# A change to a kernel

A Trainium2 kernel in Tile for eight cores. Each change is traced through the code before it is run; then its result is given, and at the end why.

## The inputs

From the reference program:

~~~python
D_MODEL = 1024
BATCH = 1
SEQ = 1024
DEPTH = 2
MIX_WIDTH = D_MODEL
POOL_WIDTH = D_MODEL // 4
SG_WIDTH = D_MODEL // 4
SB_WIDTH = D_MODEL // 2
POOL_WINDOWS = (2, 4, 8, 16)
N_POOL_GROUPS = len(POOL_WINDOWS)
POOL_GW = POOL_WIDTH // N_POOL_GROUPS
CHUNK = 128
SG_HEADS = 4
SG_HD = SG_WIDTH // SG_HEADS
SB_HD = 64
SB_HEADS = SB_WIDTH // SB_HD
Q_BLOCK = 128
IN_COLS = POOL_WIDTH + 2 * SG_WIDTH + 3 * SB_WIDTH
D_FF = 4 * D_MODEL
EPS = 1e-6
kernel_name = "hybrid_pool_sgmlp_stickbreak_block"
_drawn_inputs = setup_float32
def setup_float32(seed: int = 0) -> dict:
    key = jax.random.key(0)
    ks = jax.random.split(key, 16)
    f32 = jnp.float32
    nrm = lambda k, shape, s: jax.random.normal(k, shape, f32) * s
    return {
        "x": jax.random.normal(ks[0], (BATCH, SEQ, D_MODEL), f32),
        "norm1": 1.0 + nrm(ks[1], (DEPTH, D_MODEL), 0.02),
        "w_in": nrm(ks[2], (DEPTH, D_MODEL, IN_COLS), D_MODEL ** -0.5),
        "pool_w": nrm(ks[3], (DEPTH, N_POOL_GROUPS, POOL_GW, POOL_GW), POOL_GW ** -0.5),
        "pool_scale": 1.0 + nrm(ks[4], (DEPTH, POOL_WIDTH), 0.02),
        "sg_norm": 1.0 + nrm(ks[5], (DEPTH, SG_WIDTH), 0.02),
        "sg_w": nrm(ks[6], (DEPTH, SG_HEADS, CHUNK, CHUNK), 0.5 * CHUNK ** -0.5),
        "sg_b": 1.0 + nrm(ks[7], (DEPTH, SG_HEADS, CHUNK), 0.1),
        "w_out": nrm(ks[8], (DEPTH, MIX_WIDTH, D_MODEL), MIX_WIDTH ** -0.5),
        "norm2": 1.0 + nrm(ks[9], (DEPTH, D_MODEL), 0.02),
        "w_up": nrm(ks[10], (DEPTH, D_MODEL, D_FF), D_MODEL ** -0.5),
        "w_down": nrm(ks[11], (DEPTH, D_FF, D_MODEL), 0.5 * D_FF ** -0.5),
        "final_norm": 1.0 + nrm(ks[12], (D_MODEL,), 0.02),
    }
def setup_float32(seed=0):
    import zlib
    import numpy as np
    out = dict(_drawn_inputs(seed))
    spreads = {}
    factors = {'norm1': 3.154, 'pool_scale': 6.15, 'sg_norm': 8.0, 'norm2': 4.087, 'final_norm': 2.892}
    for name, (base, spread) in spreads.items():
        noise = np.random.default_rng([zlib.crc32(name.encode()), seed]).standard_normal(out[name].shape)
        drawn = base * np.exp(spread * noise) if base else spread * noise
        out[name] = __import__('jax').numpy.asarray(drawn.astype(out[name].dtype))
    for name, factor in factors.items():
        out[name] = (out[name] * factor).astype(out[name].dtype)
    return out
def setup_inputs():
    return {k: jnp.asarray(v).astype(jnp.bfloat16) for k, v in setup_float32(0).items()}
~~~

## The kernel

This version passes the check below. Lines that stand in the diff are not repeated here, as marked.

~~~python
import numpy as np
import ml_dtypes
import concourse.bass as bass
from concourse import mybir
from concourse.masks import make_identity
from contextlib import ExitStack
A = mybir.ActivationFunctionType
O = mybir.AluOpType
BF = mybir.dt.bfloat16
F32 = mybir.dt.float32
I32 = mybir.dt.int32
G = [list(range(8))]
D = 1024
EPS = 1e-6
POOL_W = (2, 4, 8, 16)
RSQRT_MAGIC = 0x5F3759DF
def input_shard_spec():
    c = ("core_a", "core_b", "hbm")
    return {
        "w_up": (None, None, c),
        "w_down": (None, c, None),
        "sg_w": (None, None, "hbm", None),
        "sg_b": (None, None, "hbm"),
    }
def _tables():
    tab = np.zeros((8, 128, 516), np.float32)
    s = np.concatenate([np.arange(64), np.arange(-32, 0)])[:, None]
    t = np.arange(64)[None, :]
    for c in range(8):
        for h in range(2):
            for i, w in enumerate(POOL_W):
                cnt = np.minimum(t + 64 * c + 512 * h + 1, w)
                tab[c, 0:96, 256 * h + 64 * i:256 * h + 64 * i + 64] = ((t - s >= 0) & (t - s < w)) / cnt - (t == s)
        tab[c, :, 512] = c % 2
        tab[c, :, 513] = 1 - c % 2
        tab[c, :, 514] = (np.arange(128) // 64) == c % 2
    return tab.astype(ml_dtypes.bfloat16).reshape(8 * 128, 516)
def kernel(tc, ins, outs):
    nc = tc.nc
    out = outs[0]
    tab_d = nc.inline_tensor(_tables(), name="tab")
    pid = nc.sync.partition_id()
    vpid = nc.vector.partition_id()
    with ExitStack() as st:
        cst = st.enter_context(tc.sbuf_pool(name="cst", bufs=1))
        wp = st.enter_context(tc.sbuf_pool(name="wp", bufs=1))
# ... lines 47 to 53 stand in the diff
        x0 = cst.tile([128, D], BF, name="x0")
        for h in range(2):
            nc.sync.dma_start(out=x0[64 * h:64 * h + 64, :], in_=ins["x"][0][bass.ds(pid * 64 + 512 * h, 64), :])
        vecs = cst.tile([44, 128], BF, name="vecs")
        r0 = 0
        for nm, n in (("norm1", 16), ("norm2", 16), ("pool_scale", 4)):
# ... lines 60 to 92 stand in the diff
        nc.gpsimd.memset(dmask[:], 0.0)
        nc.gpsimd.affine_select(out=dmask[:], in_=dmask[:], compare_op=O.is_ge, fill=-30000.0,
                                base=-1, pattern=[[-1, 128]], channel_multiplier=1)
        zeros = cst.tile([128, 1], BF, name="zeros")
# ... lines 97 to 102 stand in the diff
        p = ps("t", BF)
        for k in range(8):
            nc.tensor.transpose(p[:, 128 * k:128 * k + 128], x0[:, 128 * k:128 * k + 128], ident[:])
        for h in range(2):
            nc.vector.tensor_copy(xT[h][:], p[:].rearrange("p (k t) -> p k t", k=8)[:, :, 64 * h:64 * h + 64])
        p = ps("s", BF)
        nc.tensor.transpose(p[:, 0:44], vecs[:], ident[0:44, 0:44])
        vT = cst.tile([128, 44], F32, name="vT")
        nc.vector.tensor_copy(vT[:], p[:, 0:44])
        g1 = [vT[:, 8 * l:8 * l + 8] for l in range(2)]
        g2 = [vT[:, 16 + 8 * l:24 + 8 * l] for l in range(2)]
        psc = [vT[:, 32 + 2 * l:34 + 2 * l] for l in range(2)]
        gf = vT[:, 36:44]
        par = cst.tile([128, 4], F32, name="par")
        nc.vector.tensor_copy(par[:], tab[:, 512:516])
        gsg, pw, sgb, sgT = [], [], [], []
        def small_params(l):
            t = cst.tile([64, 256], BF, name=f"gsg{l}")
            nc.scalar.dma_start(out=t[:], in_=ins["sg_norm"][l:l + 1, :].broadcast_to([64, 256]))
            gsg.append(t)
            t = cst.tile([128, 2, 128], BF, name=f"pw{l}")
            nc.vector.memset(t[:], 0.0)
            for e in range(2):
                nc.scalar.dma_start(out=t[64 * e:64 * e + 64, :, 64 * e:64 * e + 64],
                                    in_=ins["pool_w"][l].rearrange("(j e) c d -> e c j d", e=2)[e])
            pw.append(t)
            t = cst.tile([128, 2, 64], BF, name=f"sgb{l}")
            for e in range(2):
                nc.scalar.dma_start(out=t[64 * e:64 * e + 64, :, :],
                                    in_=ins["sg_b"][l].rearrange("(j e) t -> e j t", e=2)[e].unsqueeze(0).broadcast_to([64, 2, 64]))
            sgb.append(t)
            raw = cst.tile([64, 4, 128], BF, name=f"sgw{l}", tag="sgw")
            nc.scalar.dma_start(out=raw[:], in_=ins["sg_w"][l].rearrange("h t s -> t h s"))
            cat = cst.tile([64, 4, 128], BF, name=f"sgc{l}", tag="sgc")
            tmp = cst.tile([64, 4, 64], BF, name=f"sgx{l}", tag="sgx")
            nc.vector.tensor_scalar(out=tmp[:], in0=raw[:, :, 0:64], scalar1=par[0:64, 1:2], scalar2=None, op0=O.mult)
            nc.vector.scalar_tensor_tensor(out=cat[:, :, 0:64], in0=raw[:, :, 64:128], scalar=par[0:64, 0:1], in1=tmp[:],
                                           op0=O.mult, op1=O.add)
            nc.vector.tensor_scalar(out=cat[:, :, 64:128], in0=raw[:, :, 0:64], scalar1=par[0:64, 0:1], scalar2=None, op0=O.mult)
            nc.gpsimd.affine_select(out=cat[:, :, 0:64], in_=cat[:, :, 0:64], compare_op=O.is_ge, fill=0.0, base=0,
                                    pattern=[[0, 4], [-1, 64]], channel_multiplier=1)
            p = ps("s", BF)
            for h in range(4):
                nc.tensor.transpose(p[:, 64 * h:64 * h + 64], cat[:, h, :], ident[0:64, 0:64])
            t = cst.tile([128, 4, 64], BF, name=f"sgT{l}")
# ... lines 148 to 284 stand in the diff
                n = (i + 1) * 128
                m = st_[i]
                P = at.tile([128, D + 1], F32, name="P")
# ... lines 288 to 295 stand in the diff
                a = st_[i]
# ... lines 297 to 420 stand in the diff
~~~

## The check

Each version is built for the chip and then run in the instruction-level simulator with its race detector on. The run must end, and the outputs must be finite and agree with the reference within bounds. A version can fail by a data race, a semaphore race, a deadlock, NaN or inf, wrong values, a read of memory that it has not written, or a refusal by the build. The simulator fills memory that was never written with NaN and refuses most reads of bytes that still belong to an earlier tile. Tile gives a tile its slot at its first write; tiles of one tag take their slots in the order in which the code first writes them, while other ready work may be reordered; a deadlock over slots is found when the kernel is built. The race detector takes semaphore waits and drains, with what follows from them, as order. Queue order serves between TensorE's matmuls and transposes, except in the row-tile case below; on another engine it does not order a compute instruction's write after an earlier compute instruction's read, whatever the distance. It also counts as data races, when nothing orders them, two engines on one PSUM bank and 32-partition quadrant, reads included; two matmuls from different row tiles of one tiling mode into one bank and quadrant; and two Pool instructions in which different Q7 cores both read or both write the same 16 partitions, the cores being counted from each operand's start partition. A wait on an engine's compute instruction covers its earlier compute instructions. Most reads of SBUF or PSUM bytes last written under another tensor's name are refused, padding included.

## Change 1, to the kernel above

~~~diff
--- before.py
+++ after.py
@@ -47,7 +47,7 @@
         sb = st.enter_context(tc.sbuf_pool(name="sb", bufs=2))
         at = st.enter_context(tc.sbuf_pool(name="at", bufs=3))
         pp = st.enter_context(tc.psum_pool(name="pp", bufs=1))
-        banks = {"f": 3, "z": 2, "t": 1, "s": 2}
+        banks = {"f": 2, "z": 2, "t": 1, "s": 3}
         def ps(tag, dtype=F32):
             n = 512 if dtype == F32 else 1024
             return pp.tile([128, n], dtype, tag=tag, name="ps_" + tag, bufs=banks[tag])
@@ -60,33 +60,32 @@
             nc.scalar.dma_start(out=vecs[r0:r0 + n, :], in_=ins[nm][:, :].flatten().rearrange("(k p) -> k p", p=128))
             r0 += n
         nc.scalar.dma_start(out=vecs[36:44, :], in_=ins["final_norm"][:].rearrange("(k p) -> k p", p=128))
-        def load_w1(l):
-            w = {}
-            src = ins["w_in"][l].rearrange("(k p) c -> p k c", p=128)
-            for nm, parts in (("q", ((768, 512),)), ("k", ((1280, 512),)), ("v", ((1792, 512),)),
-                              ("va", ((512, 256), (0, 256))), ("u", ((256, 256),))):
-                t = wp.tile([128, 8, sum(n for _, n in parts)], BF, name="w" + nm)
-                o = 0
-                for c0, n in parts:
-                    for k0 in range(0, 8, 4):
-                        nc.sync.dma_start(out=t[:, k0:k0 + 4, o:o + n], in_=src[:, k0:k0 + 4, c0:c0 + n])
-                    o += n
-                w[nm] = t
-            return w
-        def load_w2(l):
-            w = {}
-            for nm, src, kk in (("o", "w_out", 8), ("up", "w_up", 8), ("dn", "w_down", 4)):
-                s = ins[src][l].rearrange("(k p) c -> p k c", p=128)
-                t = wp.tile([128, kk, s.shape[2]], BF, name="w" + nm)
-                step = kk // 4 if nm == "o" else kk // 2
+        SYNC = mybir.DependencyInfo(mybir.DependencyClass.Sync, mybir.DependencyReason.DATA)
+        W = [{}, {}]
+        PARTS = {"q": ("w_in", ((768, 512),), 2), "k": ("w_in", ((1280, 512),), 2), "v": ("w_in", ((1792, 512),), 2),
+                 "va": ("w_in", ((512, 256), (0, 256)), 4), "u": ("w_in", ((256, 256),), 4),
+                 "o": ("w_out", ((0, 1024),), 1), "up": ("w_up", ((0, 512),), 2), "dn": ("w_down", ((0, 1024),), 1)}
+        def load(l, nm, dep=None):
+            src, parts, step = PARTS[nm]
+            s = ins[src][l].rearrange("(k p) c -> p k c", p=128)
+            kk = s.shape[1]
+            t = W[l][nm] = wp.tile([128, kk, sum(n for _, n in parts)], BF, name="w" + nm)
+            o = 0
+            for c0, n in parts:
                 for k0 in range(0, kk, step):
-                    nc.sync.dma_start(out=t[:, k0:k0 + step, :], in_=s[:, k0:k0 + step, :])
-                w[nm] = t
-            return w
-        W = [load_w1(0)]
+                    d = nc.sync.dma_start(out=t[:, k0:k0 + step, o:o + n], in_=s[:, k0:k0 + step, c0:c0 + n])
+                    if last[0] is not None:
+                        tc.add_manual_dep(d.ins, last[0].ins.name, SYNC)
+                    yield
+                o += n
+        def loads(l, names):
+            for nm in names:
+                yield from load(l, nm)
+        last = [None]
+        for _ in loads(0, ("q", "k", "v")):
+            pass
         tab = cst.tile([128, 516], BF, name="tab_s")
         nc.scalar.dma_start(out=tab[:], in_=tab_d[bass.ds(nc.scalar.partition_id() * 128, 128), :])
-        W[0].update(load_w2(0))
         ident = cst.tile([128, 128], BF, name="ident")
         make_identity(nc, ident[:])
         dmask = cst.tile([128, 128], BF, name="dmask")
@@ -97,6 +96,15 @@
         nc.gpsimd.memset(zeros[:], 0.0)
         onesD = cst.tile([128, 128], BF, name="onesD")
         nc.vector.memset(onesD[:], 1.0 / D)
+        eps = []
+        for i, v in enumerate((EPS, EPS - float(ml_dtypes.bfloat16(EPS)))):
+            t = cst.tile([1, 128], BF, name=f"eps{i}")
+            nc.vector.memset(t[:], v)
+            eps.append(t)
+        one = cst.tile([1, 64], BF, name="one")
+        nc.vector.memset(one[:], 1.0)
+        onef = cst.tile([1, 1], F32, name="onef")
+        nc.vector.memset(onef[:], 1.0)
         mhalf = cst.tile([128, 1], F32, name="mhalf")
         nc.vector.memset(mhalf[:], -0.5)
         xT = [cst.tile([128, 8, 64], F32, name=f"xT{h}") for h in range(2)]
@@ -148,137 +156,176 @@
             nc.vector.tensor_copy(t[:].rearrange("p a b -> p (a b)"), p[:, 0:256])
             sgT.append(t)
         S = {}
+        CHAIN, SIDE, FILL = 0, 1, 2
+        def mm(*args, **kw):
+            last[0] = nc.tensor.matmul(*args, **kw)
         def bc(ap, n):
             return ap.unsqueeze(2).broadcast_to([128, 8, n])
-        def norm(H, g, nm, dtype=BF):
+        def pre(H, g, nm):
+            xg = sb.tile([128, 8, 64], BF, name="xg" + nm)
+            nc.vector.tensor_tensor(out=xg[:], in0=xT[H][:], in1=bc(g, 64), op=O.mult)
             sq = sb.tile([128, 8, 64], BF, name="sq")
             nc.scalar.activation(out=sq[:], in_=xT[H][:], func=A.Square)
+            return xg, sq
+        def stats(sq, nm):
             p = ps("s")
             for k in range(8):
-                nc.tensor.matmul(p[:, 0:64], lhsT=onesD[:], rhs=sq[:, k, :], start=(k == 0), stop=(k == 7))
-            xg = sb.tile([128, 8, 64], F32, name="xg")
-            nc.vector.tensor_tensor(out=xg[:], in0=xT[H][:], in1=bc(g, 64), op=O.mult)
-            ms = sb.tile([128, 64], F32, name="ms")
-            nc.vector.tensor_scalar(out=ms[:], in0=p[:, 0:64], scalar1=EPS, scalar2=None, op0=O.add)
-            yi = sb.tile([128, 64], I32, name="yi")
-            nc.vector.tensor_scalar(out=yi[:], in0=ms[:].bitcast(I32), scalar1=1, scalar2=None, op0=O.logical_shift_right)
+                mm(p[:, 0:64], lhsT=onesD[:], rhs=sq[:, k, :], start=(k == 0), stop=False)
+            for i in range(2):
+                mm(p[:, 0:64], lhsT=eps[i][:], rhs=one[:], start=False, stop=(i == 1))
             y = sb.tile([128, 64], F32, name="y")
-            nc.vector.tensor_scalar(out=y[:].bitcast(I32), in0=yi[:], scalar1=-1.0, scalar2=float(RSQRT_MAGIC), op0=O.mult, op1=O.add)
-            for it in range(3):
+            nc.vector.tensor_scalar(out=y[:].bitcast(I32), in0=p[:, 0:64].bitcast(I32), scalar1=-0.5, scalar2=float(RSQRT_MAGIC),
+                                    op0=O.mult, op1=O.add)
+            for it in range(2):
                 a = sb.tile([128, 64], F32, name="nwa")
                 nc.vector.tensor_tensor(out=a[:], in0=y[:], in1=y[:], op=O.mult)
-                nc.vector.scalar_tensor_tensor(out=a[:], in0=a[:], scalar=-0.5, in1=ms[:], op0=O.mult, op1=O.mult)
-                y2 = sb.tile([128, 64], F32, name="nwy")
+                nc.vector.scalar_tensor_tensor(out=a[:], in0=a[:], scalar=-0.5, in1=p[:, 0:64], op0=O.mult, op1=O.mult)
+                y2 = sb.tile([128, 64], F32, name="nwy" + (nm if it else ""))
                 nc.vector.scalar_tensor_tensor(out=y2[:], in0=a[:], scalar=1.5, in1=y[:], op0=O.add, op1=O.mult)
                 y = y2
-            hT = sb.tile([128, 8, 64], dtype, name="hT" + nm, tag="hT1" if nm == "f" else "hT" + nm)
-            nc.vector.tensor_tensor(out=hT[:], in0=xg[:], in1=y[:].unsqueeze(1).broadcast_to([128, 8, 64]), op=O.mult)
-            return hT
+            return y
+        def column(r, nm):
+            p = ps("s")
+            mm(p[0:64, 0:1], lhsT=r[0:1, :], rhs=onef[:], start=True, stop=True)
+            c = sb.tile([64, 1], F32, name="col" + nm)
+            nc.vector.tensor_copy(c[:], p[0:64, 0:1])
+            return c
         def L1(l, H):
             w = W[l]
-            hT = norm(H, g1[l], "1")
+            hT, sq = pre(H, g1[l], "1")
+            yield 0, 0.7, CHAIN
+            r = stats(sq, "1")
             src = sb.tile([64, 3, 8, 64], BF, name="src")
-            p1, p2 = ps("s"), ps("s")
-            for c, nm in enumerate("qkv"):
-                p = (p1, p1, p2)[c]
+            p1 = ps("s")
+            for c, nm in enumerate("qk"):
                 for j in range(4):
-                    o = p[:, 256 * (c % 2) + 64 * j:256 * (c % 2) + 64 * j + 64]
                     for k in range(8):
-                        nc.tensor.matmul(o, lhsT=w[nm][:, k, 128 * j:128 * j + 128], rhs=hT[:, k, :], start=(k == 0), stop=(k == 7))
-                if c == 0:
-                    continue
+                        mm(p1[:, 256 * c + 64 * j:256 * c + 64 * j + 64], lhsT=w[nm][:, k, 128 * j:128 * j + 128], rhs=hT[:, k, :],
+                           start=(k == 0), stop=(k == 7))
+            p2 = ps("s")
+            for j in range(4):
+                for k in range(8):
+                    mm(p2[:, 64 * j:64 * j + 64], lhsT=w["v"][:, k, 128 * j:128 * j + 128], rhs=hT[:, k, :],
+                       start=(k == 0), stop=(k == 7))
+            for p, c0, n in ((p1, 0, 2), (p2, 2, 1)):
                 for e in range(2):
-                    cc = slice(0, 2) if c == 1 else slice(2, 3)
-                    n = 2 if c == 1 else 1
-                    dst = src[:, cc].rearrange("p c (j e) t -> p c j e t", e=2)[:, :, :, e, :]
-                    s = p[64 * e:64 * e + 64, 0:256 * n].rearrange("p (c j t) -> p c j t", c=n, j=4)
-                    (nc.scalar.copy if e else nc.vector.tensor_copy)(dst, s)
-            qkv = sb.tile([64, 3, 8, 64], BF, name=f"qkv{H}", bufs=1)
+                    dst = src[:, c0:c0 + n].rearrange("p c (j e) t -> p (c j) e t", e=2)[:, :, e, :]
+                    nc.vector.tensor_tensor(out=dst, in0=p[64 * e:64 * e + 64, 0:256 * n].rearrange("p (a t) -> p a t", t=64),
+                                            in1=r[64 * e:64 * e + 64, :].unsqueeze(1).broadcast_to([64, 4 * n, 64]), op=O.mult)
+            qkv = sb.tile([64, 3, 8, 64], BF, name=f"qkv{H}", bufs=2 - H)
             with tc.collective(replica_groups=G, shared_outs=[qkv[:]], sems=1, stream=f"s{H}") as cc:
                 n = cc.remote_dma_broadcast_einops(qkv[:], src[:], remote_sem=cc.sems[0], rearrange="R p c S f -> S p c R f")
                 cc.wait_inc(cc.sems[0], n, acquire=[qkv[:]])
+            S["qkv", l, H] = qkv
+            streams.append(Stream(gate(l, H, hT, r), SIDE, now[0]))
+            yield 3.5, 4.5, CHAIN
+        def gelu(t, shape, nm):
+            C3 = 0.044715
+            a = sb.tile(shape, F32, name="ga" + nm, bufs=1)
+            nc.scalar.activation(out=a[:], in_=t[:], func=A.Square)
+            nc.vector.scalar_tensor_tensor(out=a[:], in0=a[:], scalar=1.0 / C3, in1=t[:], op0=O.add, op1=O.mult)
+            nc.scalar.activation(out=a[:], in_=a[:], func=A.Sigmoid, scale=2 * (2 / np.pi) ** 0.5 * C3)
+            z = sb.tile(shape, F32, name="gz" + nm)
+            nc.vector.tensor_tensor(out=z[:], in0=a[:], in1=t[:], op=O.mult)
+            return z
+        def gate(l, H, hT, r):
+            w = W[l]
+            while "u" not in w:
+                yield 0, 0.5, SIDE
+            rc = column(r, "1")
             p = ps("s")
             for k in range(8):
-                nc.tensor.matmul(p[0:64, :], lhsT=hT[:, k, :], rhs=w["va"][:, k, :], start=(k == 0), stop=(k == 7))
-            zv = sb.tile([64, 256], F32, name="zv")
-            nc.scalar.activation(out=zv[:], in_=p[0:64, 0:256], func=A.Gelu_apprx_tanh)
+                mm(p[0:64, :], lhsT=hT[:, k, :], rhs=w["va"][:, k, :], start=(k == 0), stop=(k == 7))
+            zn = sb.tile([64, 256], F32, name="zn", bufs=1)
+            nc.scalar.mul(zn[:], p[0:64, 0:256], rc[:])
             acat = sb.tile([96, 256], BF, name="acat")
             vs = sb.tile([96, 256], BF, name="vs")
-            nc.vector.tensor_copy(acat[0:64, :], p[0:64, 256:512])
-            nc.vector.tensor_copy(vs[64:96, :], p[32:64, 256:512])
-            p = ps("s")
+            nc.scalar.mul(acat[0:64, :], p[0:64, 256:512], rc[:])
+            nc.vector.tensor_copy(vs[64:96, :], acat[32:64, :])
+            pu = ps("s")
             for j in range(2):
                 for k in range(8):
-                    nc.tensor.matmul(p[:, 64 * j:64 * j + 64], lhsT=w["u"][:, k, 128 * j:128 * j + 128], rhs=hT[:, k, :],
-                                     start=(k == 0), stop=(k == 7))
-            uT = sb.tile([128, 2, 64], F32, name="uT")
-            nc.scalar.activation(out=uT[:].rearrange("p a b -> p (a b)"), in_=p[:, 0:128], func=A.Gelu_apprx_tanh)
+                    mm(pu[:, 64 * j:64 * j + 64], lhsT=w["u"][:, k, 128 * j:128 * j + 128], rhs=hT[:, k, :],
+                       start=(k == 0), stop=(k == 7))
+            un = sb.tile([128, 2, 64], F32, name="un", bufs=1)
+            nc.vector.tensor_tensor(out=un[:], in0=pu[:, 0:128].rearrange("p (j t) -> p j t", j=2),
+                                    in1=r[:].unsqueeze(1).broadcast_to([128, 2, 64]), op=O.mult)
+            zv = gelu(zn, [64, 256], "v")
+            uT = gelu(un, [128, 2, 64], "u")
+            yield 3.0, 2.0, SIDE
             ms = sb.tile([64, 1], F32, name="msg")
-            jk = sb.tile([64, 256], F32, name="jk")
+            jk = sb.tile([64, 256], BF, name="jk", bufs=1)
             nc.vector.tensor_tensor_reduce(out=jk[:], in0=zv[:], in1=zv[:], scale=1.0 / 256, scalar=EPS,
                                            op0=O.mult, op1=O.add, accum_out=ms[:])
-            r = sb.tile([64, 1], F32, name="rsg")
-            nc.gpsimd.tensor_tensor(out=r[:], in0=ms[:], in1=mhalf[0:64, :], op=O.pow)
-            nc.vector.scalar_tensor_tensor(out=vs[0:64, :], in0=zv[:], scalar=r[:], in1=gsg[l][:], op0=O.mult, op1=O.mult)
+            rg = sb.tile([64, 1], F32, name="rsg")
+            nc.gpsimd.tensor_tensor(out=rg[:], in0=ms[:], in1=mhalf[0:64, :], op=O.pow)
+            yield 0, 1.0, SIDE
+            nc.vector.scalar_tensor_tensor(out=vs[0:64, :], in0=zv[:], scalar=rg[:], in1=gsg[l][:], op0=O.mult, op1=O.mult)
             vcat = sb.tile([128, 256], BF, name="vcat")
             nc.vector.tensor_copy(vcat[0:64, :], vs[0:64, :])
-            hv = sb.tile([96, 9, 256], BF, name="hv", bufs=1)
+            hv = sb.tile([96, 9, 256], BF, name="hv")
             if H == 0:
                 nc.gpsimd.memset(hv[:, 0, :], 0.0)
             else:
-                nc.vector.tensor_copy(hv[64:96, 0, :], S["hl"][64:96, :])
+                while ("hl", l) not in S:
+                    yield 0, 0.5, SIDE
+                nc.vector.tensor_copy(hv[64:96, 0, :], S["hl", l][64:96, :])
                 nc.gpsimd.memset(hv[0:64, 0, :], 0.0)
-            with tc.collective(replica_groups=G, shared_outs=[hv[:]], sems=1, stream=f"s{H}") as cc:
+            with tc.collective(replica_groups=G, shared_outs=[hv[:]], sems=1, stream=f"g{H}") as cc:
                 n = cc.remote_dma_broadcast_einops(hv[:, 1:9, :], vs[:], remote_sem=cc.sems[0], repeat="R p f -> S p R f")
                 cc.wait_inc(cc.sems[0], n, acquire=[hv[:, 1:9, :]])
+            yield 0, 5.0, SIDE
             nc.vector.tensor_copy(vcat[64:128, :], hv[0:64, bass.ds(vpid, 1), :].rearrange("p a f -> p (a f)"))
             nc.vector.tensor_copy(acat[64:96, :], hv[64:96, bass.ds(vpid, 1), :].rearrange("p a f -> p (a f)"))
             if H == 0:
-                S["hl"] = sb.tile([96, 256], BF, name="hl", bufs=1)
-                nc.vector.tensor_copy(S["hl"][64:96, :], hv[64:96, 8, :])
+                S["hl", l] = sb.tile([96, 256], BF, name="hl", bufs=1)
+                nc.vector.tensor_copy(S["hl", l][64:96, :], hv[64:96, 8, :])
+            yield 0, 0.8, SIDE
             yT = sb.tile([128, 4, 64], BF, name="yT")
             p = ps("s")
+            for g in range(4):
+                mm(p[64 * (g % 2):64 * (g % 2) + 64, 64 * (g // 2):64 * (g // 2) + 64],
+                   lhsT=acat[:, 64 * g:64 * g + 64], rhs=tab[0:96, 256 * H + 64 * g:256 * H + 64 * g + 64],
+                   start=True, stop=True)
+            dT = sb.tile([128, 2, 64], BF, name="dT")
+            nc.vector.tensor_copy(dT[:].rearrange("p a b -> p (a b)"), p[:, 0:128])
+            p = ps("s")
             for h in range(4):
-                nc.tensor.matmul(p[64 * (h % 2):64 * (h % 2) + 64, 64 * (h // 2):64 * (h // 2) + 64],
-                                 lhsT=vcat[:, 64 * h:64 * h + 64], rhs=sgT[l][:, h, :], start=True, stop=True)
-            sv = sb.tile([128, 2, 64], F32, name="sv")
+                mm(p[64 * (h % 2):64 * (h % 2) + 64, 64 * (h // 2):64 * (h // 2) + 64],
+                   lhsT=vcat[:, 64 * h:64 * h + 64], rhs=sgT[l][:, h, :], start=True, stop=True)
+            sv = sb.tile([128, 2, 64], F32, name="sv", bufs=1)
             nc.vector.tensor_tensor(out=sv[:], in0=p[:, 0:128].rearrange("p (j t) -> p j t", j=2), in1=sgb[l][:], op=O.add)
             nc.vector.tensor_tensor(out=yT[:, 2:4, :], in0=sv[:], in1=uT[:], op=O.mult)
-            p = ps("s")
-            for g in range(4):
-                nc.tensor.matmul(p[64 * (g % 2):64 * (g % 2) + 64, 64 * (g // 2):64 * (g // 2) + 64],
-                                 lhsT=acat[:, 64 * g:64 * g + 64], rhs=tab[0:96, 256 * H + 64 * g:256 * H + 64 * g + 64],
-                                 start=True, stop=True)
-            dT = sb.tile([128, 2, 64], BF, name="dT")
-            nc.vector.tensor_copy(dT[:].rearrange("p a b -> p (a b)"), p[:, 0:128])
+            yield 0.6, 0.6, SIDE
             p = ps("s")
             for j in range(2):
-                nc.tensor.matmul(p[:, 64 * j:64 * j + 64], lhsT=pw[l][:, j, :], rhs=dT[:, j, :], start=True, stop=True)
+                mm(p[:, 64 * j:64 * j + 64], lhsT=pw[l][:, j, :], rhs=dT[:, j, :], start=True, stop=True)
             for j in range(2):
                 nc.vector.tensor_scalar(out=yT[:, j, :], in0=p[:, 64 * j:64 * j + 64], scalar1=psc[l][:, j:j + 1],
                                         scalar2=None, op0=O.mult)
-            S["qkv", H], S["yT", H] = qkv, yT
+            S["yT", l, H] = yT
+            yield 0.1, 0, SIDE
         def AT(l, H):
-            qkv = S["qkv", H]
-            p = ps("s", BF)
+            while ("vg", l, 0) not in S and H == 1:
+                yield 0, 0.5, CHAIN
+            qkv = S["qkv", l, H]
+            p = ps("t", BF)
             for b in range(4):
                 nc.tensor.transpose(p[:, 64 * b:64 * b + 64], qkv[:, 2, 2 * b:2 * b + 2, :].rearrange("p a b -> p (a b)"), ident[0:64, 0:64])
-            vg = sb.tile([128, 4, 2, 64], BF, name=f"vg{H}", bufs=1)
-            nc.vector.tensor_copy(vg[:], p[:, 0:256].rearrange("p (b t) -> p b t", b=4).unsqueeze(2).broadcast_to([128, 4, 2, 64]))
-            S["vg", H] = vg
+            vg = sb.tile([128, 4, 2, 64], BF, name=f"vg{H}", bufs=2 - H)
+            S["vg", l, H] = vg
             ys = sb.tile([128, 8, 64], BF, name="ys")
             st_ = {}
             def s1(i):
-                n = (i + 1) * 128
                 m = at.tile([128, D], F32, name="m")
                 q = qkv[:, 0, 2 * (i % 4):2 * (i % 4) + 2, :].rearrange("p a b -> p (a b)")
-                for hh in range(H + 1):
+                for hh in range(H, -1, -1):
                     w_ = 512 if hh < H else 128 * (i % 4 + 1)
                     p = ps("z")
-                    nc.tensor.matmul(p[:, 0:w_], lhsT=q, rhs=S["qkv", hh][:, 1, 0:w_ // 64, :].rearrange("p a b -> p (a b)"),
-                                     start=True, stop=(hh < H))
+                    mm(p[:, 0:w_], lhsT=q, rhs=S["qkv", l, hh][:, 1, 0:w_ // 64, :].rearrange("p a b -> p (a b)"),
+                       start=True, stop=(hh < H))
                     if hh == H:
-                        nc.tensor.matmul(p[:, w_ - 128:w_], lhsT=ident[:], rhs=dmask[:], start=False, stop=True)
+                        mm(p[:, w_ - 128:w_], lhsT=ident[:], rhs=dmask[:], start=False, stop=True)
                     nc.scalar.activation(out=m[:, 512 * hh:512 * hh + w_], in_=p[:, 0:w_], func=A.Sigmoid, scale=-0.125)
                 st_[i] = m
             def s2(i):
@@ -288,8 +335,10 @@
                 nc.gpsimd.memset(P[:, n:n + 1], 1.0)
                 nc.vector.tensor_tensor_scan(out=P[:, 0:n][:, ::-1], data0=m[:, 0:n][:, ::-1], data1=zeros[:].broadcast_to([128, n]),
                                              initial=1.0, op0=O.mult, op1=O.add)
-                a = at.tile([128, D], BF, name="a", bufs=2)
-                nc.gpsimd.tensor_tensor(out=a[:, 0:n], in0=P[:, 1:n + 1], in1=P[:, 0:n], op=O.subtract)
+                a = at.tile([128, D], BF, name="a")
+                c = n // 2
+                nc.gpsimd.tensor_tensor(out=a[:, 0:c], in0=P[:, 1:c + 1], in1=P[:, 0:c], op=O.subtract)
+                nc.vector.tensor_tensor(out=a[:, c:n], in0=P[:, c + 1:n + 1], in1=P[:, c:n], op=O.subtract)
                 st_[i] = a
             def s3(i):
                 n = (i + 1) * 128
@@ -297,124 +346,174 @@
                 p = ps("t", BF)
                 for kb in range(i + 1):
                     nc.tensor.transpose(p[:, 128 * kb:128 * kb + 128], a[:, 128 * kb:128 * kb + 128], ident[:])
-                aT = at.tile([128, D], BF, name="aT", bufs=2)
+                aT = at.tile([128, D], BF, name="aT")
                 nc.scalar.copy(aT[:, 0:n], p[:, 0:n])
+                st_[i] = aT
+            def s4(i):
+                aT = st_[i]
                 p = ps("s")
                 for kb in range(i + 1):
-                    nc.tensor.matmul(p[:, 0:128], lhsT=S["vg", kb // 4][:, kb % 4].rearrange("p a b -> p (a b)"),
-                                     rhs=aT[:, 128 * kb:128 * kb + 128], start=(kb == 0), stop=(kb == i))
+                    mm(p[:, 0:128], lhsT=S["vg", l, kb // 4][:, kb % 4].rearrange("p a b -> p (a b)"),
+                       rhs=aT[:, 128 * kb:128 * kb + 128], start=(kb == 0), stop=(kb == i))
                 j = i % 4
                 nc.vector.tensor_scalar(out=ys[:, 2 * j:2 * j + 2, :].rearrange("p a b -> p (a b)"), in0=p[:, 0:128],
                                         scalar1=par[:, 2:3], scalar2=None, op0=O.mult)
             blocks = [4 * H + j for j in (3, 2, 1, 0)]
-            for step in range(6):
+            for step in range(7):
+                pe = 0.2
                 if step < 4:
                     s1(blocks[step])
-                if 1 <= step < 5:
-                    s2(blocks[step - 1])
-                if 2 <= step:
+                    pe += 0.4 * (1 + H)
+                if step == 0:
+                    nc.vector.tensor_copy(vg[:], p[:, 0:256].rearrange("p (b t) -> p b t", b=4).unsqueeze(2).broadcast_to([128, 4, 2, 64]))
+                if step < 4:
+                    s2(blocks[step])
+                if 3 <= step:
+                    s4(blocks[step - 3])
+                    pe += 0.4
+                if 2 <= step < 6:
                     s3(blocks[step - 2])
-            yg = sb.tile([128, 8, 64], BF, name="yg", bufs=1)
+                    pe += 0.5
+                if step < 6:
+                    yield pe, (1.0, 2.0)[H] if step < 5 else 1.0, CHAIN
+            yg = sb.tile([128, 8, 64], BF, name="yg")
             with tc.collective(replica_groups=G, shared_outs=[yg[:]], sems=1, stream=f"s{H}") as cc:
                 n = cc.remote_dma_broadcast_einops(yg[:], ys[:], remote_sem=cc.sems[0], rearrange="R p S f -> S p R f")
                 cc.wait_inc(cc.sems[0], n, acquire=[yg[:]])
+            S["yg", l, H] = yg
+            yield 0.5, 3.5, CHAIN
+        def L2(l, H):
+            while ("yT", l, H) not in S or "o" not in W[l]:
+                yield 0, 0.3, CHAIN
+            w, yT, yg = W[l], S["yT", l, H], S["yg", l, H]
             yp = sb.tile([128, 4, 64], BF, name="yp")
             v = yg[:].rearrange("p (j e) t -> p j e t", e=2)
             nc.vector.tensor_tensor(out=yp[:], in0=v[:, :, 0, :], in1=v[:, :, 1, :], op=O.add)
-            S["yp", H] = yp
-        def L2(l, H):
-            w = W[l]
-            yT, yp = S["yT", H], S["yp", H]
             p = ps("s")
             for b in range(8):
                 for j in range(8):
                     rhs = yT[:, j, :] if j < 4 else yp[:, j - 4, :]
-                    nc.tensor.matmul(p[:, 64 * b:64 * b + 64], lhsT=w["o"][:, j, 128 * b:128 * b + 128], rhs=rhs,
-                                     start=(j == 0), stop=(j == 7))
+                    mm(p[:, 64 * b:64 * b + 64], lhsT=w["o"][:, j, 128 * b:128 * b + 128], rhs=rhs,
+                       start=(j == 0), stop=(j == 7))
             nc.vector.tensor_tensor(out=xT[H][:], in0=xT[H][:], in1=p[:].rearrange("p (b t) -> p b t", b=8), op=O.add)
-            h2 = norm(H, g2[l], "2")
+            h2, sq = pre(H, g2[l], "2")
             hg = sb.tile([128, 8, 8, 64], BF, name="hg", tag=f"hg{H}", bufs=1)
             with tc.collective(replica_groups=G, shared_outs=[hg[:]], sems=1, stream=f"s{H}") as cc:
                 n = cc.remote_dma_broadcast_einops(hg[:].rearrange("p r k t -> p r (k t)"), h2[:].rearrange("p k t -> p (k t)"),
                                                    remote_sem=cc.sems[0], repeat="R p f -> S p R f")
                 cc.wait_inc(cc.sems[0], n, acquire=[hg[:]])
-            S["hg", H] = hg
-        def FF(l, H):
-            w, hg = W[l], S["hg", H]
+            yield 2.1, 1.6, CHAIN
+            r = stats(sq, "2")
+            r2 = sb.tile([128, 64], F32, name="r2")
+            nc.vector.tensor_tensor(out=r2[:], in0=r[:], in1=r[:], op=O.mult)
+            S["r2", H] = r2
+            yield 0.3, 3.0, FILL
+            w = W[l]
+            while ("ff", l, 0) not in S and H == 1 or "dn" not in w:
+                yield 0, 0.5, FILL
             act = sb.tile([128, 4, 512], BF, name="act")
             for m in range(4):
                 p = ps("f")
                 for k in range(8):
-                    nc.tensor.matmul(p[:].rearrange("p (r t) -> p r t", r=8), lhsT=w["up"][:, k, 128 * m:128 * m + 128],
-                                     rhs=hg[:, :, k, :], start=(k == 0), stop=(k == 7))
+                    mm(p[:].rearrange("p (r t) -> p r t", r=8), lhsT=w["up"][:, k, 128 * m:128 * m + 128],
+                       rhs=hg[:, :, k, :], start=(k == 0), stop=(k == 7))
                 rl = at.tile([128, 512], BF, name="rl", bufs=2)
                 nc.scalar.activation(out=rl[:], in_=p[:], func=A.Relu)
                 nc.vector.tensor_tensor(out=act[:, m, :], in0=rl[:], in1=rl[:], op=O.mult)
-            fs = [sb.tile([128, 8, 4, 64], BF, name=f"fs{c}", tag="fs", bufs=3) for c in range(2)]
-            fr = [sb.tile([128, 8, 256], BF, name=f"fr{c}", bufs=1) for c in range(2)]
-            with tc.collective(replica_groups=G, shared_outs=[fr[0][:], fr[1][:]], sems=2, stream=f"s{H}") as cc:
-                ns = []
-                for c in range(2):
-                    for b in range(4):
-                        p = ps("f")
-                        for k in range(4):
-                            nc.tensor.matmul(p[:], lhsT=w["dn"][:, k, 512 * c + 128 * b:512 * c + 128 * b + 128], rhs=act[:, k, :],
-                                             start=(k == 0), stop=(k == 3))
-                        eng = nc.scalar.copy if b % 2 else nc.vector.tensor_copy
-                        eng(fs[c][:, :, b, :], p[:].rearrange("p (r t) -> p r t", r=8))
-                    ns.append(cc.remote_dma_broadcast_einops(fr[c][:], fs[c][:].rearrange("p s b t -> p s (b t)"),
-                                                             remote_sem=cc.sems[c], rearrange="R p S f -> S p R f"))
-                for c in range(2):
-                    cc.wait_inc(cc.sems[c], ns[c], acquire=[fr[c][:]])
-            S["fr", H] = fr
-        def L3(l, H):
-            fr = S["fr", H]
+                yield 2.1, 0 if m < 3 else 0.9, FILL
+            fr = []
+            for c in range(2):
+                f_ = sb.tile([128, 8, 4, 64], BF, name=f"fs{c}", tag="fs", bufs=3)
+                for b in range(4):
+                    p = ps("f")
+                    for k in range(4):
+                        mm(p[:], lhsT=w["dn"][:, k, 512 * c + 128 * b:512 * c + 128 * b + 128], rhs=act[:, k, :],
+                           start=(k == 0), stop=(k == 3))
+                    eng = nc.scalar.copy if b % 2 else nc.vector.tensor_copy
+                    eng(f_[:, :, b, :], p[:].rearrange("p (r t) -> p r t", r=8))
+                    if b < 3:
+                        yield 1.05, 0, FILL
+                t = sb.tile([128, 8, 256], BF, name=f"fr{c}")
+                with tc.collective(replica_groups=G, shared_outs=[t[:]], sems=1, stream=f"s{H}") as cc:
+                    n = cc.remote_dma_broadcast_einops(t[:], f_[:].rearrange("p s b t -> p s (b t)"),
+                                                       remote_sem=cc.sems[0], rearrange="R p S f -> S p R f")
+                    cc.wait_inc(cc.sems[0], n, acquire=[t[:]])
+                fr.append(t)
+                if c == 0:
+                    yield 1.05, 0, FILL
+            S["ff", l, H] = True
+            yield 1.05, 0, CHAIN
             for c in range(2):
                 p = ps("s")
-                for r in range(8):
-                    nc.tensor.matmul(p[:, 0:256], lhsT=ident[:], rhs=fr[c][:, r, :], start=(r == 0), stop=(r == 7))
+                for q in range(8):
+                    mm(p[:, 0:256], lhsT=ident[:], rhs=fr[c][:, q, :], start=(q == 0), stop=(q == 7))
                 x_ = xT[H][:, 4 * c:4 * c + 4, :]
-                nc.vector.tensor_tensor(out=x_, in0=x_, in1=p[:, 0:256].rearrange("p (b t) -> p b t", b=4), op=O.add)
+                d = sb.tile([128, 4, 64], F32, name="d")
+                nc.vector.tensor_tensor(out=d[:], in0=p[:, 0:256].rearrange("p (b t) -> p b t", b=4),
+                                        in1=r2[:].unsqueeze(1).broadcast_to([128, 4, 64]), op=O.mult)
+                nc.vector.tensor_tensor(out=x_, in0=x_, in1=d[:], op=O.add)
+                yield 1.05, (2.5, 0.8)[c], CHAIN
         def FIN(H):
-            oT = norm(H, gf, "f")
+            xg, sq = pre(H, gf, "1")
+            yield 0, 0.7, CHAIN
+            r = stats(sq, "1")
             p = ps("t", BF)
             for k in range(8):
-                nc.tensor.transpose(p[0:64, 128 * k:128 * k + 128], oT[:, k, :], ident[:])
-            fo = sb.tile([64, D], BF, name="fo", tag="xg")
-            nc.vector.tensor_copy(fo[:], p[0:64, :])
+                nc.tensor.transpose(p[0:64, 128 * k:128 * k + 128], xg[:, k, :], ident[:])
+            yield 0.8, 1.0, CHAIN
+            rc = column(r, "f")
+            fo = sb.tile([64, D], BF, name="fo", tag="fo", bufs=1)
+            nc.vector.tensor_scalar(out=fo[:, 0:512], in0=p[0:64, 0:512], scalar1=rc[:], scalar2=None, op0=O.mult)
+            nc.scalar.mul(fo[:, 512:1024], p[0:64, 512:1024], rc[:])
             cols = ((0, 512), (512, 256), (768, 256))
             fg = [sb.tile([64, 8, 512], BF, name="fg0", tag=f"hg{H}", bufs=1)]
             fg += [at.tile([64, 8, 256], BF, name=f"fg{c}", tag="m") for c in (1, 2)]
-            with tc.collective(replica_groups=G, shared_outs=[t[:] for t in fg], sems=3, stream=f"s{H}") as cc:
-                ns = [cc.remote_dma_broadcast_einops(t[:], fo[:, c0:c0 + n], remote_sem=sem, repeat="R p f -> S p R f")
-                      for t, (c0, n), sem in zip(fg, cols, cc.sems)]
-                for t, n, sem in zip(fg, ns, cc.sems):
-                    cc.wait_inc(sem, n, acquire=[t[:]])
             for t, (c0, n) in zip(fg, cols):
+                with tc.collective(replica_groups=G, shared_outs=[t[:]], sems=1, stream=f"s{H}") as cc:
+                    i = cc.remote_dma_broadcast_einops(t[:], fo[:, c0:c0 + n], remote_sem=cc.sems[0], repeat="R p f -> S p R f")
+                    cc.wait_inc(cc.sems[0], i, acquire=[t[:]])
                 nc.sync.dma_start(out=out[0][512 * H:512 * H + 512, c0:c0 + n].rearrange("(r p) f -> p r f", p=64), in_=t[:])
+            yield 0, 0, CHAIN
+        class Stream:
+            def __init__(self, gen, cls, ready):
+                self.gen, self.cls, self.ready = gen, cls, ready
+        now = [0.0]
+        streams = []
+        queue = []
+        def chain(H):
+            for l in range(2):
+                yield from L1(l, H)
+                if (l, H) == (0, 0):
+                    queue.append(loads(0, ("va", "u", "o", "up", "dn")))
+                if (l, H) == (0, 1):
+                    queue.append(loads(1, ("q", "k", "v", "va", "u", "o")))
+                yield from AT(l, H)
+                yield from L2(l, H)
+                if (l, H) == (0, 1):
+                    queue.append(loads(1, ("up", "dn")))
+            yield from FIN(H)
         small_params(0)
-        L1(0, 0)
-        L1(0, 1)
-        AT(0, 0)
-        L2(0, 0)
-        small_params(1)
-        AT(0, 1)
-        W.append(load_w1(1))
-        FF(0, 0)
-        L2(0, 1)
-        L3(0, 0)
-        L1(1, 0)
-        AT(1, 0)
-        FF(0, 1)
-        W[1].update(load_w2(1))
-        L2(1, 0)
-        L3(0, 1)
-        L1(1, 1)
-        AT(1, 1)
-        FF(1, 0)
-        L2(1, 1)
-        L3(1, 0)
-        FIN(0)
-        FF(1, 1)
-        L3(1, 1)
-        FIN(1)
+        with tc.manual_schedule(engines={mybir.EngineType.PE, mybir.EngineType.Activation, mybir.EngineType.DVE}):
+            streams += [Stream(chain(0), CHAIN, 0.0), Stream(chain(1), CHAIN, 3.0)]
+            loaded = 0.0
+            extra = [(6.0, lambda: small_params(1))]
+            while streams:
+                ready = [s for s in streams if s.ready <= now[0] + 0.05]
+                if not ready:
+                    now[0] = min(s.ready for s in streams)
+                    continue
+                s = min(ready, key=lambda s: (s.cls, s.ready))
+                try:
+                    pe, lat, s.cls = next(s.gen)
+                    now[0] += pe
+                    s.ready = now[0] + lat
+                except StopIteration:
+                    streams.remove(s)
+                if extra and now[0] >= extra[0][0]:
+                    extra.pop(0)[1]()
+                while queue and loaded <= now[0]:
+                    try:
+                        next(queue[0])
+                        loaded = max(loaded, now[0] - 2.0) + 0.9
+                    except StopIteration:
+                        queue.pop(0)
~~~

### Trace

1. Hunks, in order.
- PSUM `banks`: "f" 3→2, "s" 2→3, still 8 in all.
- `load_w1`/`load_w2` become a generator `load` that yields after each DMA and records `W[l][nm]`.
- New constants `eps`, `one`, `onef`.
- `norm` splits into `pre`, `stats` and `column`. The scaling by the norm moves behind the matmuls.
- `L1`, `gate`, `AT`, `L2` and `FIN` become generators. `hv`, `fr`, `yg`, `qkv0` and `vg0` get two slots; `a` and `aT` get three. `d`, `r2`, `fo` and the gelu temporaries are new tags.
- A Python simulator of time chooses the code order, under `manual_schedule`.

2. PSUM: 2+2+1+3 = 8 banks of 2 KiB, which is exactly what a partition has. Are tiles held across yields? In AT, the outer `p` of tag "t" is read by the `vg` copy in step 0, before the first yield. In FIN, "t" is held over one yield while other streams could allocate it. By then the code is near its end.

3. `stats`: `eps[i][:]` is [1,128] and `one` is [1,64], so K=1, and EPS is added as two bf16 parts. `in0=p[:, 0:64].bitcast(I32)` times -0.5 plus the magic number runs in fp32. That loses a few low bits of the seed, and two Newton steps cover the loss. Each of these DVE instructions has at most one PSUM tensor input. The scale `r` is positive, so Relu squared commutes with it as `r2`. The numbers hold.

4. `gate`: `vs[64:96, :]` is copied from `acat[32:64, :]`, one input, with quadrant starts. `column` is an fp32 matmul with K=1. Both are legal.

5. When does `gate` read `w["u"]`? The guard is `while "u" not in w`. The name is set by `t = W[l][nm] = wp.tile(...)` before the first DMA. "u" has step 4 over kk=8, so it takes two DMAs with a yield between them. Simulated times:
- At 0, chain 0 runs `pre` and is ready at 0.7. The rest of its L1 takes now to 4.2, and it is ready at 8.7. gate(0,0) is appended.
- At 4.2 chain 1 runs `pre`. At 4.9 it runs the rest; now = 8.4, ready 12.9. gate(0,1) is appended. Both gates spin by 0.5.
- At 8.7 chain 0 queues va, u, o, up, dn and runs AT step 0; now = 9.3. Three va DMAs are issued (`loaded` 8.2, 9.1, 10.0). The gates spin to 9.8, then 10.3.
- At 10.3 AT step 1 runs; now = 10.9. The fourth va DMA gives `loaded` = 10.9.

6. If 10.9 <= 10.9 holds in floating point, u's first DMA is issued and `loaded` = 11.8. gate(0,0), ready since 10.3, then finds "u" and emits matmuls over k = 0..7, while `t[:, 4:8]` has no writer yet in the code. If rounding says otherwise, the gates spin to 11.4. gate(0,0) spins once more, the queue issues u's first half, and gate(0,1) reads the unwritten half. Either way `w["u"][:, 4:8, ...]` is read before anything writes it. This is a genuine fault, of kind G, if the kernel gets as far as running.

7. Does SBUF still hold it? Growth is large, so bytes per partition are added up (a tile on fewer partitions still takes its bytes on all).
- wp, one slot each: q, k, v 3×8192 = 24576; va 8192; u 4096; o 16384; up 8192; dn 8192. Sum 69632.
- at: m 3×4096 = 12288; P 3×4100 = 12300; a 3×2048 = 6144; aT 6144; rl 2048. Sum 38924.

8. sb, two slots unless marked otherwise:
- xg1, xg2, sq: 6144. y, nwa, nwy, nwy1, nwy2: 2560. src 6144; qkv0 6144; qkv1 3072. Running 24064.
- ga 1024+512; gz 2048+1024; zn 1024; un 512. Running 30208.
- acat 1024, vs 1024, jk 512, vcat 1024, hv 9216, hl 512. Running 43520.
- yT 1024, dT 512, sv 512, vg0 2048, vg1 1024, ys 2048, yg 2048, yp 1024. Running 53760.
- hg0 and hg1 16384; act 8192; fs 12288; fr0 and fr1 16384. Running 107008.
- d 2048, r2 512, fo 2048. Sum 111616.

9. cst from the printed lines:
- x0 2048, vecs 256, tab 1032, ident and dmask 512, onesD 256, eps 512, one 128.
- xT 4096, vT 176, gsg 1024, pw 1024, sgb 512.
- sgw 1024, sgc 1024, sgx 512, sgT 1024, and 26 for the small columns.
- About 15186 in all.

Total: 69632 + 38924 + 111616 + 15186 = 235358 bytes.

10. The Trainium skill's SBUF page gives 224 KiB active per partition, 229376 bytes, and about 208 KiB (212992) usable after the descriptor scratch. 235358 exceeds both.

As a check on the method, the version before is counted the same way. sb is about 92160, since `fr`, `hv` and `yg` had one slot, `qkv0` and `vg0` had one, and `d`, `r2` and a separate `fo` were absent. at is 34828, wp 69632 and cst about 14542. That gives about 211162, just under 212992, so the passing kernel fits and the count is consistent. The change adds roughly 24 KB to a memory with under 2 KB free.

11. Could a shrunk tag undo this? `xg` went to bf16 and `ms`, `yi` and the old `hT` tags went; all are already in the sum. No pool closes before another opens, since all sit on one ExitStack.

12. Other places. Two AT streams can overlap with three `a` slots. A blocked DVE write of `a` still lets PE reach the transposes that free the older slot, so no cycle shows there. The gate collectives moved to stream `g{H}`; no printed line shows a conflict.

13. Weighing: two faults stand. The space shortage arises when the pools are laid out, before any instruction runs, and it does not depend on the schedule. The early read of the second half of "u" would be met only in the run. The forecast is that the build refuses the kernel for lack of SBUF; the unwritten read is the second candidate.

Verdict before the run: the build refuses it (chance of passing: 5 in 100).

### Result

The version was refused by the build.

~~~text
ValueError: Not enough space for pool "at" with 38.09375 kb per partition, max_allocated=0 in MemoryType.SB. There was 15.625 kb per partition left
Pool allocated at kernel.py:58
~~~

## Trying a fix

Steps 7 to 10 found it. Pool "at" needs 38.09375 kb, 39008 bytes with P padded, and 15.625 kb remain: 23008 bytes short. One slot for fr0, fr1, act, hv and src and two for fs free 24064. Step 6's early W entry is mended too.

~~~diff
--- before.py
+++ after.py
@@ -70,5 +70,5 @@
             s = ins[src][l].rearrange("(k p) c -> p k c", p=128)
             kk = s.shape[1]
-            t = W[l][nm] = wp.tile([128, kk, sum(n for _, n in parts)], BF, name="w" + nm)
+            t = wp.tile([128, kk, sum(n for _, n in parts)], BF, name="w" + nm)
             o = 0
             for c0, n in parts:
@@ -79,4 +79,5 @@
                     yield
                 o += n
+            W[l][nm] = t
         def loads(l, names):
             for nm in names:
@@ -196,5 +197,5 @@
             yield 0, 0.7, CHAIN
             r = stats(sq, "1")
-            src = sb.tile([64, 3, 8, 64], BF, name="src")
+            src = sb.tile([64, 3, 8, 64], BF, name="src", bufs=1)
             p1 = ps("s")
             for c, nm in enumerate("qk"):
@@ -264,5 +265,5 @@
             vcat = sb.tile([128, 256], BF, name="vcat")
             nc.vector.tensor_copy(vcat[0:64, :], vs[0:64, :])
-            hv = sb.tile([96, 9, 256], BF, name="hv")
+            hv = sb.tile([96, 9, 256], BF, name="hv", bufs=1)
             if H == 0:
                 nc.gpsimd.memset(hv[:, 0, :], 0.0)
@@ -412,5 +413,5 @@
             while ("ff", l, 0) not in S and H == 1 or "dn" not in w:
                 yield 0, 0.5, FILL
-            act = sb.tile([128, 4, 512], BF, name="act")
+            act = sb.tile([128, 4, 512], BF, name="act", bufs=1)
             for m in range(4):
                 p = ps("f")
@@ -424,5 +425,5 @@
             fr = []
             for c in range(2):
-                f_ = sb.tile([128, 8, 4, 64], BF, name=f"fs{c}", tag="fs", bufs=3)
+                f_ = sb.tile([128, 8, 4, 64], BF, name=f"fs{c}", tag="fs", bufs=2)
                 for b in range(4):
                     p = ps("f")
@@ -434,5 +435,5 @@
                     if b < 3:
                         yield 1.05, 0, FILL
-                t = sb.tile([128, 8, 256], BF, name=f"fr{c}")
+                t = sb.tile([128, 8, 256], BF, name=f"fr{c}", bufs=1)
                 with tc.collective(replica_groups=G, shared_outs=[t[:]], sems=1, stream=f"s{H}") as cc:
                     n = cc.remote_dma_broadcast_einops(t[:], f_[:].rearrange("p s b t -> p s (b t)"),
~~~

The savings exceed the shortage by 1056 bytes. The "ff" and "dn" guards keep feed-forward phases apart, and "hl" orders the two hv tiles within a layer, so single slots should not form a cycle. W names a weight only after its last DMA. The remaining risk is the new interleaving: three slots of `a` for two attention streams, PSUM tag "t", or a race in an unexercised part. Chance of passing: 57 in 100.

The patched version passed the check.

The run confirms that the patched version fits and finishes cleanly in the check; it was not run on a chip. The patch cures the shortage. It gives up the second slot that the change gave `hv`, `fr0` and `fr1`, and slots that `src`, `act` and `fs` had before, so some overlap is no longer possible. Another place to save space is `aT`: each step's `s4` reads the old tile before `s3` writes the next. One slot fewer there would free only 2048 bytes, which does not cure the shortage alone, and it was not run. No hunk was tested alone.

## Why change 1 failed

The rule that decides the case is the partition's capacity. The Trainium skill's SBUF page gives the usable size, and Tile reserves every slot of every tag in all the open pools, each padded to a multiple of 32 bytes. Before the change about 1.5 KB stayed free, because `hv`, `yg`, `fr0`, `fr1`, `qkv0` and `vg0` had one slot each, `a` and `aT` two, and `fo` shared tag `xg`.

On a chip. The build refuses this version, so no program exists and nothing reaches a chip.

The trace in hindsight. The forecast was right, by the right cause: steps 7 to 10.

Step 7, `at` "Sum 38924", is false: padding `P` to 4128 gives 39008, the message's figure.

Step 8, "Sum 111616", omits `col1`, `colf`, `msg` and `rsg`, 2×32 bytes each: 111872.

Step 9, "About 15186", lacks padding: 15328.

Step 10's 235358 therefore becomes 235840; the message with a limit of about 208 KiB implies about 236000. Step 10's count of the version before has the same gaps: `at` is 34912, not 34828, `sb` 92288 and `cst` 14656, so the total is 211488, which still fits.

The result of change 1 settles the space doubt only. The second fault of steps 5 and 6, the early read of `w["u"]`, was never run. Its times recount correctly in both rounding cases. The patched version lacks it: `W[l][nm] = t` now follows the last DMA.

To carry over. When a change raises `bufs`, or adds or enlarges tags, in a kernel whose SBUF is nearly full, add every pool up in bytes per partition, each slot padded to a multiple of 32 bytes, before tracing the schedule.
